# A change to a kernel

A Trainium2 kernel in raw Bass. Each change is traced through the code before it is run; then its result is given, and at the end why.

## The inputs

From the reference program:

~~~python
D_MODEL = 2048
BATCH = 1
SEQ = 256
DEPTH = 1
ATT_HEADS = 16
ATT_KV_HEADS = 4
ATT_HEAD_DIM = 64
ATT_GROUP = ATT_HEADS // ATT_KV_HEADS
WINDOW = 128
ATT_BLOCK = 128
M_HEADS = 4
M_QK_DIM = 128
M_V_DIM = 256
M_CHUNK = 64
CONV_WIDTH = 4
D_FF = 5632
EPS = 1e-6
ATT_Q = ATT_HEADS * ATT_HEAD_DIM
ATT_KV = ATT_KV_HEADS * ATT_HEAD_DIM
M_QK = M_HEADS * M_QK_DIM
M_V = M_HEADS * M_V_DIM
IN_SIZES = (ATT_Q, ATT_KV, ATT_KV, M_QK, M_QK, M_V, M_V, M_HEADS, M_HEADS, D_MODEL, D_MODEL)
D_IN = ATT_Q + 2 * ATT_KV + 2 * M_QK + 2 * M_V + 2 * M_HEADS + 2 * D_MODEL
kernel_name = "hybrid_swa_mlstm_macaron_block"
_drawn_inputs = setup_inputs
def setup_inputs(seed: int = 0) -> dict:
    key = jax.random.key(seed)
    ks = jax.random.split(key, 24)
    Ld = DEPTH
    def nrm(k, shape, scale):
        return jax.random.normal(k, shape, jnp.float32) * scale
    def gain(k, n):
        return 1.0 + 0.02 * jax.random.normal(k, (Ld, n), jnp.float32)
    dsc = D_MODEL ** -0.5
    fsc = D_FF ** -0.5
    return {
        "x": nrm(ks[0], (BATCH, SEQ, D_MODEL), 1.0),
        "ffn1_pre_g": gain(ks[1], D_MODEL),
        "ffn1_wg": nrm(ks[2], (Ld, D_MODEL, D_FF), dsc),
        "ffn1_wu": nrm(ks[3], (Ld, D_MODEL, D_FF), dsc),
        "ffn1_wd": nrm(ks[4], (Ld, D_FF, D_MODEL), fsc),
        "ffn1_post_g": gain(ks[5], D_MODEL),
        "mix_pre_g": gain(ks[6], D_MODEL),
        "w_in": nrm(ks[7], (Ld, D_MODEL, D_IN), dsc),
        "conv_w": nrm(ks[8], (Ld, CONV_WIDTH, 2 * M_QK), CONV_WIDTH ** -0.5),
        "conv_b": nrm(ks[9], (Ld, 2 * M_QK), 0.02),
        "attn_sinks": nrm(ks[10], (Ld, ATT_HEADS), 0.5),
        "m_igate_b": nrm(ks[11], (Ld, M_HEADS), 0.1),
        "m_fgate_b": jnp.linspace(3.0, 6.0, M_HEADS, dtype=jnp.float32)[None, :] + nrm(ks[12], (Ld, M_HEADS), 0.1),
        "m_head_g": gain(ks[13], M_V),
        "w_attn_up": nrm(ks[14], (Ld, ATT_Q, D_MODEL), ATT_Q ** -0.5),
        "w_mlstm_up": nrm(ks[15], (Ld, M_V, D_MODEL), M_V ** -0.5),
        "w_out": nrm(ks[16], (Ld, D_MODEL, D_MODEL), dsc),
        "mix_post_g": gain(ks[17], D_MODEL),
        "ffn2_pre_g": gain(ks[18], D_MODEL),
        "ffn2_wg": nrm(ks[19], (Ld, D_MODEL, D_FF), dsc),
        "ffn2_wu": nrm(ks[20], (Ld, D_MODEL, D_FF), dsc),
        "ffn2_wd": nrm(ks[21], (Ld, D_FF, D_MODEL), fsc),
        "ffn2_post_g": gain(ks[22], D_MODEL),
    }
def setup_inputs(seed=0):
    import zlib
    import numpy as np
    out = dict(_drawn_inputs(seed))
    spreads = {}
    factors = {'ffn1_pre_g': 2.901,
     'ffn1_post_g': 4.286,
     'conv_b': 5.032,
     'm_igate_b': 64.0,
     'm_head_g': 12.284,
     'mix_post_g': 11.02,
     'ffn2_pre_g': 19.41,
     'ffn2_post_g': 34.702,
     'attn_sinks': 5.657}
    for name, (base, spread) in spreads.items():
        noise = np.random.default_rng([zlib.crc32(name.encode()), seed]).standard_normal(out[name].shape)
        drawn = base * np.exp(spread * noise) if base else spread * noise
        out[name] = __import__('jax').numpy.asarray(drawn.astype(out[name].dtype))
    for name, factor in factors.items():
        out[name] = (out[name] * factor).astype(out[name].dtype)
    return out
~~~

## The kernel

This version passes the check below. Parts that the changes do not touch are left out, as marked.

~~~python
from contextlib import ExitStack
import numpy as np
import concourse.bass as bass
from concourse import mybir
F32 = mybir.dt.float32
F32R = mybir.dt.float32r
ALU = mybir.AluOpType
ACT = mybir.ActivationFunctionType
AX = mybir.AxisListType
P = 128
EPS = 1e-6
MASKED = -1e30
def hybrid_layer(nc: bass.Bass, x, ffn1_pre_g, ffn1_wg, ffn1_wu, ffn1_wd, ffn1_post_g, mix_pre_g,
# ... lines 14 to 16 left out
    _, SEQ, D = x.shape
    F = ffn1_wg.shape[2]
    NT = SEQ // P
    ND = D // P
    NF = F // P
    COLS = 512
    NCB = D // COLS
# ... lines 24 to 29 left out
    MQK = conv_w.shape[2] // 2
# ... lines 31 to 36 left out
    RAW = 4
    SPL = 4
    KC = 4
    BLOCK_CHUNKS = ND // KC
    NFB = F // COLS
# ... lines 42 to 51 left out
    OFF_GM = OFF_GA + D
    IN_BLOCKS = ([("k", 0, OFF_K)] + [("q", j, j * COLS) for j in range(2)]
                 + [("mqk", 0, OFF_MQ), ("mqk", 1, OFF_MK)]
                 + [("mv", j, OFF_MV + j * COLS) for j in range(2)]
                 + [("mo", j, OFF_MO + j * COLS) for j in range(2)]
                 + [("ga", j, OFF_GA + j * COLS) for j in range(4)]
                 + [("gm", j, OFF_GM + j * COLS) for j in range(4)])
# ... lines 59 to 63 left out
    C_DOWN = [C_UP[0] + UP_CHUNKS, 0]
    C_MIX = C_DOWN[0] + NF
    C_OUT = C_MIX + END_SLOT // 2
    C_UP[1] = C_OUT + ND
    C_DOWN[1] = C_UP[1] + UP_CHUNKS
# ... lines 69 to 74 stand in the diff
    LAST_QUAD = [(q, half) for half in range(2) for q in range(RAW)]
    Y_END = [2 * (C_DOWN[0] + NF), 2 * (C_OUT + ND), 2 * (C_DOWN[1] + NF)]
    assert all(c % RAW == 0 for c in C_UP + C_DOWN + [C_MIX, C_OUT])
    T_DOWN = [0, NF + ND]
# ... lines 79 to 97 left out
    def group_at(s, offset):
        g, rest = divmod(s - G0 - offset, 8)
        return g if rest == 0 and 0 <= g < NG else None
    ctx = ExitStack()
    with ctx:
        def sb(name, shape, dt=F32, where=ctx):
            return where.enter_context(nc.sbuf_tensor(name, shape, dt))
        def sem(name):
            return ctx.enter_context(nc.semaphore(name))
# ... lines 107 to 109 left out
        x_hi = sb("x_hi", [P, ND, SEQ], F32R)
        x_lo = sb("x_lo", [P, ND, SEQ], F32R)
        h = sb("h", [P, NT, D])
        gain = sb("gain", [P, D])
        att = gain[:, :].rearrange("p (c t) -> p c t", t=SEQ)
        rows = sb("rows", [P, P])
        cols = sb("cols", [P, P])
        ident = sb("ident", [P, P])
# ... lines 118 to 120 left out
        ones = sb("ones", [P, SEQ])
# ... lines 122 to 125 left out
        wg_raw = sb("wg_raw", [P, ND, 2 * MH])
        wg_hi = sb("wg_hi", [P, ND, 2 * MH], F32R)
        wg_lo = sb("wg_lo", [P, ND, 2 * MH], F32R)
        stat = sb("stat", [P, 64])
# ... lines 130 to 136 stand in the diff
        rs_q = stat[:, 20:22]
        m_stat = sb("m_stat", [P, 64])
        r_col = m_stat[:, 0:8].rearrange("p (t h) -> p t h", t=NT)
# ... lines 140 to 147 left out
        G_PRE = [0, ND, 2 * ND]
        G_TAP = 3 * ND
        G_BIAS = G_TAP + CONV * 2 * MQK // P
        NROWS = G_BIAS + 2 * MQK // P
        with ExitStack() as part:
# ... lines 153 to 158 stand in the diff
            smo = sb("smo", [P, NT, MV], F32, part)
            y = sb("y", [P, NT, D], F32, part)
            gm = sb("gm", [P, NCB, NT * COLS], F32, part)
            rows4 = sb("rows4", [MH, 4, SEQ], F32, part)
        conv_out = m_in[:, 0:2 * MH * SEQ].rearrange("p (c t) -> p c t", t=SEQ)
        mval = m_in[:, 2 * MH * SEQ:].rearrange("p (t h d) -> p t h d", t=NT, h=MH)
        y_T = m_in[:, 0:ND * SEQ].rearrange("p (c t) -> p c t", t=SEQ)
        att_qT = attn_in[:, 0:2048].rearrange("p (c t) -> p c t", t=SEQ)
        att_kT = attn_in[:, 2048:3072].rearrange("p (c t) -> p c t", t=SEQ)
# ... lines 168 to 172 left out
        CP = SEQ + CONV - 1
        conv_in = y_flat[:, 0:8 * CP].rearrange("p (c n) -> p c n", n=CP)
        stage = y_flat[:, 8 * CP:8 * CP + NT * COLS].rearrange("p (t n) -> p t n", t=NT)
        probs = gm[:, 0:2, :]
        probs_T = gm[:, 2:4, :]
        m_h = gm[:, 2:4, :]
# ... lines 179 to 184 stand in the diff
        gain_in = sem("gain_in")
        raw_full = [sem(f"raw_full{i}") for i in range(RAW)]
        hi_ready = sem("hi_ready")
        lo_ready = sem("lo_ready")
        w_used = sem("w_used")
        const_step = sem("const_step")
        const_ready = sem("const_ready")
        rows_turned = sem("rows_turned")
        cols_ready = sem("cols_ready")
        h_turned = sem("h_turned")
        x_hi_ready = sem("x_hi_ready")
        x_lo_ready = sem("x_lo_ready")
# ... lines 197 to 203 stand in the diff
        y_squared = sem("y_squared")
# ... lines 205 to 210 stand in the diff
        hid_a = sem("hid_a")
        hid_v = sem("hid_v")
        act_step = sem("act_step")
# ... lines 214 to 269 left out
        def src_tile(phase, n):
            return hid[:, n, :] if phase != "out" else y_T[:, n, :]
        block = ctx.enter_context(nc.Block())
        @block.sync
        def _(sp):
            def load_x(cb):
                c = slice(cb * COLS, (cb + 1) * COLS)
                sp.dma_start(h[:, :, c], x[0].rearrange("(t p) d -> p t d", p=P)[:, :, c]).then_inc(x_in[cb], 16)
            def load(c, slot, src, shape, first=False, after_rows=False):
                if after_rows:
                    sp.wait_ge(lo_ready, 2 * (c - slot) - RAW + 1 + slot)
                elif not first:
                    sp.wait_ge(lo_ready, 2 * c - 2 * RAW + 2)
# ... lines 283 to 285 left out
                sp.dma_start(dst, src).then_inc(raw_full[slot], 16)
            def by_columns(w, k0, col):
                return w.rearrange("(k p) n -> p k n", p=P)[:, k0:k0 + KC, bass.ds(col, COLS)]
            def up_block(e, i, col, first=False):
                for n, w in enumerate((WG[e], WU[e])):
                    for q in range(BLOCK_CHUNKS):
                        j = n * BLOCK_CHUNKS + q
                        if first and e == 0 and j < NCB:
                            load_x(CBO[j])
                        load(C_UP[e] + i * 2 * BLOCK_CHUNKS + j, j % RAW, by_columns(w, KC * CBO[q], col), True,
                             first and j < RAW and e == 0, first and j < RAW and e == 1)
            def by_rows(w, base, n):
# ... lines 298 to 303 stand in the diff
                    up_block(e, i + 1, i * COLS + COLS)
                by_rows(WD[e], C_DOWN[e], NF)
                if e == 0:
                    c = C_MIX
                    for _, _, col in IN_BLOCKS:
                        for q in range(BLOCK_CHUNKS):
                            load(c, c % RAW, by_columns(w_in[0], KC * CBO[q], col), True, after_rows=c < C_MIX + RAW)
                            c += 1
                    for w in (w_attn_up[0], w_mlstm_up[0]):
                        with sp.Fori(0, NCB // 2) as i:
                            for b in range(2):
                                for q in range(UP_BLOCK_CHUNKS):
                                    j = b * UP_BLOCK_CHUNKS + q
                                    load(c + i * 2 * UP_BLOCK_CHUNKS + j, j % RAW,
                                         by_columns(w, KC * q, i * (2 * COLS) + b * COLS), True)
# ... lines 319 to 325 stand in the diff
        @block.gpsimd
        def _(pool):
            steps = [0]
            def step(ins):
                steps[0] += 1
                ins.then_inc(const_step, 1)
                pool.wait_ge(const_step, steps[0])
            step(pool.memset(ident[:, :], 0.0))
            step(pool.affine_select(out=ident[:, :], in_=ident[:, :], compare_op=ALU.not_equal, fill=1.0, base=0,
# ... lines 335 to 340 stand in the diff
                pool.dma_start(gate_b[:, 0:1], m_igate_b.rearrange("a h -> h a")).then_inc(misc_in, 16)
                pool.dma_start(gate_b[:, 1:2], m_fgate_b.rearrange("a h -> h a")).then_inc(misc_in, 16)
            pool.dma_start(sinks[:, :], attn_sinks.to_broadcast([P, HEADS])).then_inc(misc_in, 16)
            pool.dma_start(head_g[:, :], m_head_g.to_broadcast([P, MV])).then_inc(misc_in, 16)
            step(pool.iota(dist[:, :], pattern=[[-1, 2 * P]], base=P, channel_multiplier=1,
                           allow_small_or_imprecise_dtypes=True))
            step(pool.affine_select(out=dist[:, :], in_=dist[:, :], compare_op=ALU.is_ge, fill=-MASKED, base=P,
                                    pattern=[[-1, 2 * P]], channel_multiplier=1))
            step(pool.affine_select(out=dist[:, :], in_=dist[:, :], compare_op=ALU.is_gt, fill=-MASKED, base=0,
                                    pattern=[[1, 2 * P]], channel_multiplier=-1))
            step(pool.memset(future[:, :], 0.0))
            step(pool.affine_select(out=future[:, :], in_=future[:, :], compare_op=ALU.is_ge, fill=MASKED, base=0,
                                    pattern=[[1, P]], channel_multiplier=-1))
            step(pool.memset(sel[:, :, :], 0.0))
            pool.affine_select(out=sel[:, :, :], in_=sel[:, :, :], compare_op=ALU.not_equal, fill=-1.0, base=0,
                               pattern=[[-1, MH], [0, P]], channel_multiplier=1).then_inc(const_ready, 1)
            def inverse_root(ms, dst, wait, count, done):
                pool.wait_ge(wait, count)
# ... lines 359 to 374 stand in the diff
            for b in range(NT):
                inverse_root(ms_m[:, b, :], rs_m[:, b, :], m_ms, b + 1, m_rstd)
            pool.wait_ge(att_split_lo, 4)
# ... lines 378 to 384 stand in the diff
        def _(act):
            steps = [0]
            def step(ins):
                steps[0] += 1
                ins.then_inc(act_step, 1)
                act.wait_ge(act_step, steps[0])
            def split_hi(H, half, slot, hw, raw_wait, first=False):
                if half == 0:
                    act.wait_ge(raw_full[slot], raw_wait)
                if not first:
                    act.wait_ge(w_used, H - SPL + 1)
                act.activation(w_hi[:, hw, :], raw[:, slot, half * HALF:(half + 1) * HALF], ACT.Copy).then_inc(hi_ready, 1)
# ... lines 397 to 403 stand in the diff
                    k = k_tile(u) + kk
                    ins = act.activation(x_hi[:, k, :], ps[:, 6 + u % 2, kk * SEQ:(kk + 1) * SEQ], ACT.Identity,
                                         scale=cols[:, G_PRE[e] + k:G_PRE[e] + k + 1])
                ins.then_inc(x_hi_ready, 1)
            def square_h(e, t):
                if e == 0 and t == 0:
# ... lines 410 to 420 stand in the diff
                    split(u + 2)
                    if u >= ND // 2 - NT:
                        square_h(e, u - (ND // 2 - NT))
            def silu_gate(e, i, base, started):
                act.wait_ge(w_used, 2 * C_UP[e] + i * 4 * BLOCK_CHUNKS + 2 * BLOCK_CHUNKS)
                if started:
                    act.wait_ge(prod_ready, e * NFB + i)
                for t in range(NT):
                    ins = act.activation(silu[:, t, :], ps[:, base + t, :], ACT.Silu, scale=rs_h[:, t:t + 1])
                ins.then_inc(silu_ready, 1)
            def copy_hidden(e, i, base):
                act.wait_ge(prod_turned, e * NFB + i + 1)
                act.activation(hid[:, bass.ds(i * 4, 2), :], ps[:, base, :].rearrange("p (a b) -> p a b", a=2),
                               ACT.Copy).then_inc(hid_a, 1)
            def up_block(e, i, even, first, very_first=False):
                base = 4 if even else 0
                def split(j):
                    H = 2 * C_UP[e] + i * 4 * BLOCK_CHUNKS + j
                    split_hi(H, j % 2, (j // 2) % RAW, j % SPL, (i * 2 + C_UP[e] // RAW + j // 2 // RAW + 1) * 16,
                             very_first and j < SPL)
                if first:
                    begin(e and 2, 2 * C_UP[e], split)
                for j in range(ND // 2 + 2 if first else 0, 4 * BLOCK_CHUNKS):
# ... lines 444 to 449 stand in the diff
                        silu_gate(e, i, base, not first)
            def x_split(T, n, slot, phase):
                act.activation(x_hi[:, slot, :], src_tile(phase, n), ACT.Copy).then_inc(xs_hi_ready, 1)
            def rows_quad(base_c, T0, i, phase, e=None, tail=None, last=False):
                for j, (q, half) in enumerate(LAST_QUAD if last else QUAD):
                    split_hi(2 * base_c + i * 2 * RAW + j, half, q, j % SPL, (i + base_c // RAW + 1) * 16)
                    if half == 0:
# ... lines 457 to 459 left out
                        elif q == 0:
                            act.wait_ge(yt_a, i + 1)
                            act.wait_ge(yt_v, i + 1)
# ... lines 463 to 479 stand in the diff
                    up_block(e, it * 2 + 1, False, False)
                    up_block(e, it * 2 + 2, True, False)
                if e == 0:
                    act.wait_ge(wg_in, 16)
                    act.activation(wg_hi[:, :, :], wg_raw[:, :, :], ACT.Copy).then_inc(wg_hi_ready, 1)
                rows_quad(C_DOWN[e], T_DOWN[e], 0, "down", e,
                          tail=lambda: copy_hidden(e, NFB - 1, 4))
# ... lines 487 to 502 stand in the diff
                bank = 4 + 2 * (b % 2)
                if kind in ("A", "M"):
                    return
                act.wait_ge(w_used, H_MIX + ends(b) + 1)
                if kind == "k":
                    act.wait_ge(ones_v, 2)
                    act.activation(stage[:, 0, :].rearrange("p (h r d) -> p h r d", h=KVH, r=2),
                                   ps[:, bank, 0:ATT_KV].rearrange("p (h r d) -> p h r d", h=KVH, r=1).to_broadcast([P, KVH, 2, HD]),
                                   ACT.Identity, scale=rs_h[:, 0:1])
                    act.activation(att_v[:, 0, :], ps[:, bank, ATT_KV:2 * ATT_KV], ACT.Identity,
                                   scale=rs_h[:, 0:1]).then_inc(ev_a, 1)
                elif kind in ("q", "mqk"):
# ... lines 515 to 517 left out
                    act.activation(stage[:, 0, :], ps[:, bank, :], ACT.Identity,
                                   scale=(rs_q if kind == "q" else rs_h)[:, 0:1]).then_inc(ev_a, 1)
                elif kind == "mv":
                    act.activation(mval[:, 0, 2 * j:2 * j + 2, 0:VD], ps[:, bank, :].rearrange("p (h d) -> p h d", h=2),
                                   ACT.Identity, scale=rs_h[:, 0:1]).then_inc(ev_a, 1)
                else:
                    for t in range(NT):
                        if kind == "mo":
                            dst = smo[:, t, j * COLS:(j + 1) * COLS]
                        elif kind == "ga":
                            dst = y[:, t, j * COLS:(j + 1) * COLS]
                        else:
                            dst = gm[:, j, t * COLS:(t + 1) * COLS]
                        ins = act.activation(dst, ps[:, bank + t, :], ACT.Sigmoid, scale=rs_h[:, t:t + 1])
                    ins.then_inc(ev_a, 1)
            def copy_y(j):
                act.wait_ge(y_turned, j + 1)
                act.activation(y_T[:, 4 * j:4 * j + 2, :], ps[:, Y_BANK[j], :].rearrange("p (a n) -> p a n", a=2),
                               ACT.Copy).then_inc(yt_a, 1)
# ... lines 537 to 542 left out
            def split(s):
                split_static(H_MIX + s)
            begin(1, H_MIX, split)
            act.wait_ge(h_rstd, 2)
            for s in range(END_SLOT):
# ... lines 548 to 561 left out
                if s in TURN_COPY:
                    b = TURN_COPY[s]
                    act.wait_ge(stage_turned, b + 1)
                    act.activation(turned_tile(b, 0), ps[:, 0, :].rearrange("p (a n) -> p a n", a=2),
                                   ACT.Copy).then_inc(turn_a, 1)
# ... lines 567 to 574 left out
                if g is not None:
                    K = P * (g % 2 + 1)
# ... lines 577 to 583 left out
                if g is not None:
                    act.wait_ge(p_turned, g + 1)
                    act.activation(probs_T[:, g % 2, 0:COLS], ps[:, 2, :], ACT.Copy).then_inc(pt_a, 1)
                g = group_at(s, 9)
                if g is not None:
                    j, b = divmod(g, 2)
                    act.wait_ge(pv_done, g + 1)
                    act.activation(att[:, 2 * j:2 * j + 2, b * P:(b + 1) * P],
                                   ps[:, 2, 0:2 * P].rearrange("p (a n) -> p a n", a=2), ACT.Copy).then_inc(pv_out, 1)
# ... lines 593 to 599 left out
                for b in range(NT):
                    if s == 97 + 6 * b:
# ... lines 602 to 608 left out
                        for hd in range(MH):
                            ins = act.activation(gm[:, b, hd * VD:(hd + 1) * VD], m_h[:, b, hd * VD:(hd + 1) * VD], ACT.Square,
                                                 accum_out=sq_m[:, b, hd:hd + 1])
                        ins.then_inc(m_squared, 1)
                if s == 115:
                    act.wait_ge(m_turned, 1)
                    act.activation(m_T[:, 0:4, :], ps[:, 0:2, :].rearrange("p a (c n) -> p (a c) n", c=2),
                                   ACT.Copy).then_inc(mt_a, 1)
                if SPLIT_SLOT <= s < SPLIT_SLOT + 8:
# ... lines 618 to 623 left out
                    act.activation(x_hi[:, k:k + 2, :], src[:, 2 * (q % 4):2 * (q % 4) + 2, :],
                                   ACT.Copy).then_inc(att_split, 1)
                for j in range(NCB - 2):
                    if s == evac_slot(NIN + NCB + j) + 3:
                        copy_y(j)
            copy_y(NCB - 2)
            rows_quad(C_OUT, T_OUT, 0, "out", tail=lambda: copy_y(NCB - 1))
# ... lines 631 to 638 stand in the diff
            def step(ins):
                steps[0] += 1
                ins.then_inc(dve_step, 1)
                dve.wait_ge(dve_step, steps[0])
            def split_lo(H, half, slot, hw):
                dve.wait_ge(hi_ready, H + 1)
                dve.tensor_tensor(w_lo[:, hw, :], raw[:, slot, half * HALF:(half + 1) * HALF],
                                  w_hi[:, hw, :].bitcast(F32), ALU.subtract).then_inc(lo_ready, 1)
            def turn_in_pair(e, u):
                dve.wait_ge(x_hi_ready, e * ND // 2 + u + 1)
                for kk in range(2):
                    k = k_tile(u) + kk
                    ins = dve.scalar_tensor_tensor(out=x_lo[:, k, :], in0=ps[:, 6 + u % 2, kk * SEQ:(kk + 1) * SEQ],
                                                   scalar=cols[:, G_PRE[e] + k:G_PRE[e] + k + 1],
                                                   in1=x_hi[:, k, :].bitcast(F32), op0=ALU.mult, op1=ALU.subtract)
                ins.then_inc(x_lo_ready, 1)
# ... lines 655 to 686 stand in the diff
                dve.wait_ge(silu_ready, e * NFB + i + 1)
                if not first:
                    dve.wait_ge(prod_turned, e * NFB + i)
                for t in range(NT):
                    ins = dve.scalar_tensor_tensor(out=prod[:, t, :], in0=ps[:, base + 2 + t, :],
                                                   scalar=rs_h[:, t:t + 1], in1=silu[:, t, :],
                                                   op0=ALU.mult, op1=ALU.mult)
                ins.then_inc(prod_ready, 1)
            def copy_hidden(e, i, base):
                dve.wait_ge(prod_turned, e * NFB + i + 1)
                dve.tensor_copy(hid[:, bass.ds(i * 4 + 2, 2), :],
                                ps[:, base + 1, :].rearrange("p (a b) -> p a b", a=2)).then_inc(hid_v, 1)
            def up_block(e, i, even, first):
                base = 4 if even else 0
                def split(j):
                    split_lo(2 * C_UP[e] + i * 4 * BLOCK_CHUNKS + j, j % 2, (j // 2) % RAW, j % SPL)
                if first:
                    begin(e and 2, split, 1.0)
                for j in range(ND // 2 if first else 0, 4 * BLOCK_CHUNKS):
                    split(j)
                    if j == 2 and not first:
                        gated(e, i - 1, 4 - base, first=isinstance(i, int) and i == 1)
                    if j == 7 and not first:
                        copy_hidden(e, i - 1, 4 - base)
            def rows_quad(base_c, T0, i, phase, e=None, tail=(), last=False):
                for j, (q, half) in enumerate(LAST_QUAD if last else QUAD):
                    split_lo(2 * base_c + i * 2 * RAW + j, half, q, j % SPL)
                    if half == 0:
# ... lines 715 to 736 left out
            def split(s):
                split_lo(H_MIX + s, s % 2, (s // 2) % RAW, s % SPL)
            begin(1, split, 0.5)
            dve.wait_ge(h_rstd, 2)
            dve.tensor_scalar(rs_q, rs_h, HD ** -0.5, None, ALU.mult).then_inc(q_scale, 1)
            dve.wait_ge(q_scale, 1)
            def evacuate(b):
                kind, j = kinds[b], IN_BLOCKS[b][1] if b < NIN else (b - NIN) % NCB
                bank = 4 + 2 * (b % 2)
                if kind in ("mo", "ga", "gm"):
                    return
                dve.wait_ge(w_used, H_MIX + ends(b) + 1)
                if kind == "k":
# ... lines 750 to 753 left out
                    dve.tensor_scalar(att_v[:, 1, :], ps[:, bank + 1, ATT_KV:2 * ATT_KV], rs_h[:, 1:2], None,
                                      ALU.mult).then_inc(ev_v, 1)
                elif kind in ("q", "mqk"):
                    dve.wait_ge(stage_turned, b)
                    dve.tensor_scalar(stage[:, 1, :], ps[:, bank + 1, :], (rs_q if kind == "q" else rs_h)[:, 1:2],
                                      None, ALU.mult).then_inc(ev_v, 1)
                elif kind == "mv":
                    dve.tensor_scalar(mval[:, 1, 2 * j:2 * j + 2, 0:VD], ps[:, bank + 1, :].rearrange("p (h d) -> p h d", h=2),
                                      rs_h[:, 1:2], None, ALU.mult).then_inc(ev_v, 1)
# ... lines 763 to 789 left out
            for s in range(END_SLOT):
# ... lines 791 to 805 left out
                if s == 19:
# ... lines 807 to 813 left out
                    dve.tensor_tensor(l_m, F_, f_R, ALU.add).then_inc(rows_ready, 1)
# ... lines 815 to 839 left out
                if g is not None:
                    j, b = divmod(g, 2)
                    K = P * (b + 1)
                    st = a_stat[:, g % 2]
                    dve.wait_ge(scored, g + 1)
                    for hh in range(GROUP):
                        slope = float(np.exp2(np.float32(-8.0 * (GROUP * j + hh + 1) / HEADS)))
                        off = (hh // 2) * K
# ... lines 848 to 858 left out
                if g is not None:
                    K = P * (g % 2 + 1)
# ... lines 861 to 865 left out
                    dve.tensor_tensor(pv, pv, st[:, 7, :].rearrange("p (h k) -> p h k", k=1).to_broadcast([P, GROUP, K]),
                                      ALU.mult).then_inc(normed, 1)
                g = group_at(s, 7)
                if g is not None and g % 2:
                    dve.wait_ge(p_turned, g + 1)
                    dve.tensor_copy(probs_T[:, g % 2, COLS:2 * COLS], ps[:, 3, :]).then_inc(pt_v, 1)
# ... lines 872 to 876 left out
                if s == 87:
# ... lines 878 to 882 left out
                    dve.tensor_tensor(wt[:, :, 2 * P:3 * P], bc[:, :, P:2 * P], fut, ALU.add).then_inc(wt_arg, 1)
# ... lines 884 to 890 left out
                for b in range(NT):
# ... lines 892 to 904 left out
                    if s == 99 + 6 * b:
                        dve.wait_ge(m_squared, b + 1)
                        dve.tensor_scalar(ms_m[:, b, :], sq_m[:, b, :], 1.0 / VD, EPS, ALU.mult, ALU.add).then_inc(m_ms, 1)
                    if s == 101 + 6 * b:
                        dve.wait_ge(m_rstd, b + 1)
                        for hd in range(MH):
                            c = slice(hd * VD, (hd + 1) * VD)
                            ins = dve.scalar_tensor_tensor(out=smo[:, b, c], in0=m_h[:, b, c], scalar=rs_m[:, b, hd:hd + 1],
                                                           in1=smo[:, b, c], op0=ALU.mult, op1=ALU.mult)
# ... lines 914 to 929 left out
            with dve.Fori(1, ND // RAW - 1) as i:
                rows_quad(C_OUT, T_OUT, i, "out")
# ... lines 932 to 939 stand in the diff
                xh = x_hi[:, x_tile, t * P:(t + 1) * P]
                pe.matmul(dst, xh, w_hi[:, w, n0:n0 + COLS], start=start, stop=False)
                pe.matmul(dst, xh, w_lo[:, w, n0:n0 + COLS], start=False, stop=False)
                return pe.matmul(dst, x_lo[:, x_tile, t * P:(t + 1) * P], w_hi[:, w, n0:n0 + COLS], start=False, stop=stop)
            def turn(dst, src):
# ... lines 945 to 951 stand in the diff
                    pe.wait_ge(x_lo_ready, e * ND // 2 + u - 1)
                for kk in range(2):
                    for t in range(NT):
                        k = k_tile(u) + kk
                        n = kk * SEQ + t * P
                        ins = turn(ps[:, 6 + u % 2, n:n + P], h[:, t, k * P:(k + 1) * P])
# ... lines 958 to 968 stand in the diff
            def turn_y(j):
                pe.wait_ge(y_ready, j + 1)
# ... lines 971 to 973 left out
                for c in range(4):
                    for t in range(NT):
                        n = (c % 2) * SEQ + t * P
                        ins = turn(ps[:, Y_BANK[j] + c // 2, n:n + P], y[:, t, (4 * j + c) * P:(4 * j + c + 1) * P])
                ins.then_inc(y_turned, 1)
            def turn_hidden(e, i, base):
                pe.wait_ge(prod_ready, e * NFB + i + 1)
                pe.wait_ge(silu_ready, e * NFB + i + 1)
                for a in range(2):
                    for kk in range(2):
                        for t in range(NT):
                            c = (2 * a + kk) * P
                            ins = turn(ps[:, base + a, kk * SEQ + t * P:kk * SEQ + (t + 1) * P], prod[:, t, c:c + P])
# ... lines 987 to 1008 stand in the diff
            def row_half(H, T, slot, w, half, start, stop):
                pe.wait_ge(lo_ready, H + 1)
                pe.wait_ge(xs_lo_ready, T + 1)
                for t in range(NT):
                    for c in range(2):
                        ins = three(ps[:, 4 * half + 2 * c + t, :], slot, t, w, c * COLS, start, stop)
                ins.then_inc(w_used, 1)
            def rows_quad(base_c, T0, i, first, tail=None):
                for j, (q, half) in enumerate(QUAD):
                    if tail and j == 1:
                        tail()
                    row_half(2 * base_c + i * 2 * RAW + j, T0 + i * RAW + q, q, j % SPL, half,
                             first and q == 0, False)
            def last_rows_quad(base_c, T0, i):
                H = 2 * base_c + i * 2 * RAW
                for j, (q, half) in enumerate(LAST_QUAD[:RAW]):
                    row_half(H + j, T0 + i * RAW + q, q, j % SPL, half, False, q == RAW - 1)
                pe.wait_ge(lo_ready, H + 2 * RAW)
                for c in range(2):
                    for t in range(NT):
                        for q in range(RAW):
                            ins = three(ps[:, 4 + 2 * c + t, :], q, t, q, c * COLS, False, q == RAW - 1)
                            if c == t == 1:
                                ins.then_inc(w_used, 1)
                        if not c == t == 1:
                            ins.then_inc(y_bank, 1)
# ... lines 1035 to 1040 left out
            def swiglu(e):
# ... lines 1042 to 1049 left out
                def tail():
                    turn_hidden(e, NFB - 1, 4)
                    pe.wait_ge(hid_a, (e + 1) * NFB)
# ... lines 1053 to 1064 stand in the diff
                        k = k_tile(q) + kk
                        for t in range(NT):
                            dst = ps[:, 2, t * 2 * MH:(t + 1) * 2 * MH]
                            first, last = q == kk == t == 0, q == 7 and kk == t == 1
                            xh = x_hi[:, k, t * P:(t + 1) * P]
                            pe.matmul(dst, xh, wg_hi[:, k, :], start=first, stop=False, skip_group_check=True)
                            pe.matmul(dst, xh, wg_lo[:, k, :], start=False, stop=False, skip_group_check=True)
                            ins = pe.matmul(dst, x_lo[:, k, t * P:(t + 1) * P], wg_hi[:, k, :], start=False, stop=last,
# ... lines 1073 to 1079 stand in the diff
                else:
                    b, q = divmod(s - A_SLOT, 4)
                    b += NIN
                    last, k = q == 3, k_tile(q if s < M_SLOT else 4 + q)
                    if b == NIN:
                        pe.wait_ge(att_split_lo, q + 1)
                    if b == NIN + NCB:
                        pe.wait_ge(att_split_lo, 4 + q + 1)
                if q == 0 and b >= 2:
                    pe.wait_ge(ev_a, act_evacs(b - 2))
                    if dve_evacs(b - 2):
# ... lines 1091 to 1096 stand in the diff
                ins.then_inc(w_used, 1)
                if 4 <= s < 8:
                    gates(s)
            begin(1, in_half)
            for s in range(ND // 2, END_SLOT):
                in_half(s)
                if s == 12:
                    pe.wait_ge(gates_ready, 1)
                    for n in range(2):
                        for t in range(NT):
                            ins = turn(ps[0:MH, 3, n * SEQ + t * P:n * SEQ + (t + 1) * P],
                                       gates_tok[:, t, n * MH:(n + 1) * MH])
                    ins.then_inc(gates_turned, 1)
                if s == 22:
                    pe.wait_ge(rows_ready, 1)
                    for t in range(NT):
                        for n, row in enumerate((0, 2)):
                            c = t * 2 * MH + n * MH
                            ins = pe.transpose(ps[:, 3, c:c + MH], rows4[:, row, t * P:(t + 1) * P], ident[0:MH, 0:MH])
# ... lines 1116 to 1131 left out
                if g is not None:
                    j, b = divmod(g, 2)
                    K = P * (b + 1)
# ... lines 1135 to 1146 left out
                if g is not None:
                    j, b = divmod(g, 2)
                    K = P * (b + 1)
# ... lines 1150 to 1244 left out
~~~

## The check

Each version is built for the chip and then run in the instruction-level simulator with its race detector on. The run must end, and the outputs must be finite and agree with the reference within bounds. A version can fail by a data race, a semaphore race, a deadlock, NaN or inf, wrong values, a read of memory that it has not written, or a refusal by the build. The simulator fills memory that was never written with NaN and refuses most reads of bytes that still belong to an earlier tile. The race detector takes semaphore waits and drains, with what follows from them, as order. Queue order serves between TensorE's matmuls and transposes, except in the row-tile case below; on another engine it does not order a compute instruction's write after an earlier compute instruction's read, whatever the distance. It also counts as data races, when nothing orders them, two engines on one PSUM bank and 32-partition quadrant, reads included; two matmuls from different row tiles of one tiling mode into one bank and quadrant; and two Pool instructions in which different Q7 cores both read or both write the same 16 partitions, the cores being counted from each operand's start partition. A wait on an engine's compute instruction covers its earlier compute instructions. Most reads of SBUF or PSUM bytes last written under another tensor's name are refused, padding included.

## Change 1, to the kernel above

~~~diff
--- before.py
+++ after.py
@@ -69,6 +69,8 @@
     H_MIX = 2 * C_MIX
     CBO = (3, 2, 0, 1)
     assert NCB == BLOCK_CHUNKS == 4
+    PIECES = 2 + NCB - 1
+    POOL_PIECES = NCB - 1
     def k_tile(q):
         return KC * CBO[q // 2] + 2 * (q % 2)
     QUAD = [(q, half) for q in range(RAW) for half in range(2)]
@@ -130,7 +132,6 @@
         sq_y = stat[:, 0:8].rearrange("p (t c) -> p t c", t=NT)
         ms_y = stat[:, 8:10]
         rs_y = stat[:, 10:12]
-        rs_yh = stat[:, 12:14]
         sq_h = stat[:, 14:16]
         ms_h = stat[:, 16:18]
         rs_h = stat[:, 18:20]
@@ -153,6 +154,8 @@
             hid = sb("hid", [P, NF, SEQ], F32, part)
             silu = sb("silu", [P, NT, COLS], F32, part)
             prod = sb("prod", [P, NT, COLS], F32, part)
+        dropped = hid[:, 0:NT * D // SEQ, :].rearrange("p a b -> p (a b)")
+        z = hid[:, NT * D // SEQ:2 * NT * D // SEQ, :].rearrange("p (a c) b -> p a (c b)", a=NCB * NT)
         with ExitStack() as part:
             attn_in = sb("attn_in", [P, 3584], F32, part)
             m_in = sb("m_in", [P, 2 * MH * SEQ + NT * MH * (VD + 1)], F32, part)
@@ -179,6 +182,7 @@
         m_T = conv_out
         ps = ctx.enter_context(nc.psum_tensor("ps", [P, 8, COLS], F32))
         x_in = [sem(f"x_in{i}") for i in range(NCB)]
+        gain_rows_in = sem("gain_rows_in")
         rows_in = sem("rows_in")
         misc_in = sem("misc_in")
         wg_in = sem("wg_in")
@@ -197,7 +201,7 @@
         xs_hi_ready = sem("xs_hi_ready")
         xs_lo_ready = sem("xs_lo_ready")
         y_bank = sem("y_bank")
-        y_scaled = sem("y_scaled")
+        z_ready = sem("z_ready")
         h_squared = sem("h_squared")
         h_ms = sem("h_ms")
         h_rstd = sem("h_rstd")
@@ -205,6 +209,7 @@
         y_ms = sem("y_ms")
         y_rstd = sem("y_rstd")
         h_ready = sem("h_ready")
+        h_ready_pool = sem("h_ready_pool")
         silu_ready = sem("silu_ready")
         prod_ready = sem("prod_ready")
         prod_turned = sem("prod_turned")
@@ -298,6 +303,7 @@
                 with sp.Fori(0, n // RAW) as i:
                     for q in range(RAW):
                         load(base + i * RAW + q, q, w[bass.ds(i * (RAW * P) + q * P, P), :], False)
+            sp.dma_start(rows[0:ND, :], ffn1_pre_g[0].rearrange("(k p) -> k p", p=P)).then_inc(gain_rows_in, 16)
             for e in range(2):
                 up_block(e, 0, 0, first=True)
                 with sp.Fori(0, NFB - 1) as i:
@@ -319,7 +325,9 @@
                         c += NCB * UP_BLOCK_CHUNKS
                     by_rows(w_out[0], C_OUT, ND)
             for i, cb in enumerate(CBO):
-                sp.wait_ge(h_ready, 2 * NCB + i + 1)
+                sp.wait_ge(h_ready, 2 * PIECES + i + 2)
+                if i:
+                    sp.wait_ge(h_ready_pool, 2 * POOL_PIECES + i)
                 sp.dma_start(out[0].rearrange("(t p) d -> p t d", p=P)[:, :, cb * COLS:(cb + 1) * COLS],
                              h[:, :, cb * COLS:(cb + 1) * COLS]).then_inc(stored, 16)
             sp.wait_ge(stored, 16 * NCB)
@@ -335,6 +343,7 @@
                                     pattern=[[-1, P]], channel_multiplier=1))
             pool.memset(neg_half[:, :], -0.5).then_inc(const_ready, 1)
             pool.memset(ones[:, :], 1.0).then_inc(const_ready, 1)
+            pool.wait_ge(hi_ready, 4)
             pool.dma_start(gain[:, :], ffn1_post_g.to_broadcast([P, D])).then_inc(gain_in, 16)
             with nc.allow_non_contiguous_dma(reason="a few gate columns and biases"):
                 pool.dma_start(wg_raw[:, :, :], w_in[0].rearrange("(k p) n -> p k n", p=P)[:, :, OFF_GATES:OFF_GA]).then_inc(wg_in, 16)
@@ -359,16 +368,18 @@
                 pool.tensor_tensor(dst, ms, neg_half[:, 0:ms.shape[1]], ALU.pow).then_inc(done, 1)
             def post(p):
                 inverse_root(ms_y, rs_y, y_ms, p + 1, y_rstd)
-                for i, cb in enumerate(CBO):
+                pool.wait_ge(y_rstd, p + 1)
+                pool.wait_ge(z_ready, (p + 1) * NCB * NT)
+                for cb in CBO[1:]:
                     c = slice(cb * COLS, (cb + 1) * COLS)
-                    pool.wait_ge(y_scaled, NCB * p + i + 1)
-                    for t in range(NT):
-                        ins = pool.tensor_tensor(h[:, t, c], h[:, t, c], (prod, silu)[i % 2][:, t, :], ALU.add)
-                    ins.then_inc(h_ready, 1)
+                    z_1 = z[:, 2 * cb + 1, :]
+                    step(pool.tensor_scalar(z_1, z_1, rs_y[:, 1:2], None, ALU.mult))
+                    pool.tensor_tensor(h[:, 1, c], z_1, h[:, 1, c], ALU.add).then_inc(h_ready_pool, 1)
             pool.wait_ge(const_ready, 3)
             inverse_root(ms_h, rs_h, h_ms, 1, h_rstd)
             post(0)
-            pool.wait_ge(h_ready, NCB)
+            pool.wait_ge(h_ready, PIECES)
+            pool.wait_ge(h_ready_pool, POOL_PIECES)
             pool.memset(mval[:, :, :, VD:VD + 1], 1.0).then_inc(ones_v, 1)
             pool.memset(conv_in[:, :, 0:CONV - 1], 0.0).then_inc(ones_v, 1)
             inverse_root(ms_h, rs_h, h_ms, 2, h_rstd)
@@ -378,7 +389,7 @@
             pool.dma_start(gain[:, :], mix_post_g.to_broadcast([P, D])).then_inc(gain_in, 16)
             post(1)
             inverse_root(ms_h, rs_h, h_ms, 3, h_rstd)
-            pool.wait_ge(h_ready, 2 * NCB)
+            pool.wait_ge(z_ready, 2 * NCB * NT)
             pool.dma_start(gain[:, :], ffn2_post_g.to_broadcast([P, D])).then_inc(gain_in, 16)
             post(2)
         @block.scalar
@@ -397,7 +408,6 @@
             def split_static(H, first=False):
                 c = H // 2
                 split_hi(H, H % 2, c % RAW, H % SPL, 16 * (c // RAW + 1), first)
-            dropped = hid[:, 0:NT * D // SEQ, :].rearrange("p a b -> p (a b)")
             def turn_in(e, u):
                 act.wait_ge(h_turned, e * ND // 2 + u + 1)
                 for kk in range(2):
@@ -410,11 +420,27 @@
                     for cb in range(NCB):
                         act.wait_ge(x_in[cb], 16)
                 if e and t == 0:
-                    act.wait_ge(h_ready, e * NCB)
+                    act.wait_ge(h_ready, e * PIECES)
+                    act.wait_ge(h_ready_pool, e * POOL_PIECES)
                 act.activation(dropped[:, t * D:(t + 1) * D], h[:, t, :], ACT.Square,
                                accum_out=sq_h[:, t:t + 1]).then_inc(h_squared, 1)
+            def squares_of_y(p, before_last=None):
+                for bank in range(NCB * NT):
+                    if bank == 0:
+                        act.wait_ge(w_used, Y_END[p] - RAW)
+                    elif bank == NCB * NT - 1:
+                        if before_last:
+                            before_last()
+                        act.wait_ge(w_used, Y_END[p])
+                    elif bank >= NCB:
+                        act.wait_ge(y_bank, 3 * p + bank - NCB + 1)
+                    act.activation(dropped[:, bank * COLS:(bank + 1) * COLS], ps[:, bank, :], ACT.Square,
+                                   accum_out=sq_y[:, bank % NT, bank // NT:bank // NT + 1]).then_inc(y_squared, 1)
             def begin(e, H0, split):
-                split(0)
+                if e:
+                    squares_of_y(e - 1, lambda: split(0))
+                else:
+                    split(0)
                 split(1)
                 for u in range(ND // 2):
                     turn_in(e, u)
@@ -444,6 +470,9 @@
                     split(j)
                     if j == 7 and not first:
                         copy_hidden(e, i - 1, 4 - base)
+                    if j == 9 and first and e == 0:
+                        act.wait_ge(rows_turned, 2)
+                        act.activation(cols[:, ND:NROWS], ps[:, 0, ND:NROWS], ACT.Copy).then_inc(cols_ready, 1)
                     if j == 10:
                         if first:
                             act.wait_ge(h_rstd, e * 2 + 1)
@@ -463,17 +492,6 @@
                         x_split(T0 + i * RAW + q, i * RAW + q, q, phase)
                     if tail and j == 3:
                         tail()
-            def squares_of_y(p):
-                for bank in range(NCB * NT):
-                    if bank == 0:
-                        act.wait_ge(w_used, Y_END[p] - RAW)
-                    elif bank == NCB * NT - 1:
-                        act.wait_ge(w_used, Y_END[p])
-                    elif bank >= NCB:
-                        act.wait_ge(y_bank, 3 * p + bank - NCB + 1)
-                    ins = act.activation(dropped[:, bank * COLS:(bank + 1) * COLS], ps[:, bank, :], ACT.Square,
-                                         accum_out=sq_y[:, bank % NT, bank // NT:bank // NT + 1])
-                ins.then_inc(y_squared, 1)
             def swiglu(e):
                 up_block(e, 0, True, True, very_first=(e == 0))
                 with act.Fori(0, NFB // 2) as it:
@@ -487,16 +505,15 @@
                 with act.Fori(1, NF // RAW - 1) as i:
                     rows_quad(C_DOWN[e], T_DOWN[e], i, "down", e)
                 rows_quad(C_DOWN[e], T_DOWN[e], NF // RAW - 1, "down", e, last=True)
-                squares_of_y(2 * e)
-            n_rows = 0
-            for v in (ffn1_pre_g[0], mix_pre_g[0], ffn2_pre_g[0]):
+            act.wait_ge(rows_turned, 1)
+            act.activation(cols[:, 0:ND], ps[:, 5, 0:ND], ACT.Copy).then_inc(cols_ready, 1)
+            act.wait_ge(cols_ready, 1)
+            n_rows = ND
+            for v in (mix_pre_g[0], ffn2_pre_g[0]):
                 act.dma_start(rows[n_rows:n_rows + ND, :], v.rearrange("(k p) -> k p", p=P)).then_inc(rows_in, 16)
                 n_rows += ND
             act.dma_start(rows[G_TAP:G_BIAS, :], conv_w[0].rearrange("j (k p) -> (j k) p", p=P)).then_inc(rows_in, 16)
             act.dma_start(rows[G_BIAS:NROWS, :], conv_b[0].rearrange("(k p) -> k p", p=P)).then_inc(rows_in, 16)
-            act.wait_ge(rows_turned, 1)
-            act.activation(cols[:, 0:NROWS], ps[:, 5, 0:NROWS], ACT.Copy).then_inc(cols_ready, 1)
-            act.wait_ge(cols_ready, 1)
             swiglu(0)
             def evacuate(b):
                 kind, j = kinds[b], IN_BLOCKS[b][1] if b < NIN else 0
@@ -631,8 +648,8 @@
             with act.Fori(1, ND // RAW - 1) as i:
                 rows_quad(C_OUT, T_OUT, i, "out")
             rows_quad(C_OUT, T_OUT, ND // RAW - 1, "out", last=True)
-            squares_of_y(1)
             swiglu(1)
+            squares_of_y(2)
         @block.vector
         def _(dve):
             steps = [0]
@@ -655,32 +672,47 @@
             def mean_square_h(e):
                 dve.wait_ge(h_squared, 2 * e + 2)
                 dve.tensor_scalar(ms_h, sq_h, 1.0 / D, EPS, ALU.mult, ALU.add).then_inc(h_ms, 1)
-            def scale_y(p, i):
-                cb = CBO[i]
-                if i >= 2:
-                    dve.wait_ge(h_ready, NCB * p + i - 1)
-                for t in range(NT):
-                    ins = dve.scalar_tensor_tensor(out=(prod, silu)[i % 2][:, t, :], in0=ps[:, 2 * cb + t, :],
-                                                   scalar=rs_y[:, t:t + 1], in1=gain[:, cb * COLS:(cb + 1) * COLS],
-                                                   op0=ALU.mult, op1=ALU.mult)
-                ins.then_inc(y_scaled, 1)
-            def norm_y(p, factor):
-                dve.wait_ge(y_squared, p + 1)
+            def gain_y(p, bank):
+                dve.wait_ge(y_squared, p * NCB * NT + bank + 1)
+                c = bank // NT * COLS
+                dve.tensor_tensor(z[:, bank, :], ps[:, bank, :], gain[:, c:c + COLS], ALU.mult).then_inc(z_ready, 1)
+            def norm_y(p, factor, before_last=None):
+                dve.wait_ge(gain_in, 16 * (p + 1))
+                for bank in range(NCB * NT - 1):
+                    gain_y(p, bank)
+                if before_last:
+                    before_last()
+                dve.wait_ge(y_squared, (p + 1) * NCB * NT)
                 step(dve.tensor_reduce(ms_y, sq_y, AX.X, ALU.add))
                 dve.tensor_scalar(ms_y, ms_y, 1.0 / (D * factor * factor), EPS / (factor * factor), ALU.mult,
                                   ALU.add).then_inc(y_ms, 1)
+                gain_y(p, NCB * NT - 1)
+                dve.wait_ge(z_ready, (p + 1) * NCB * NT)
                 dve.wait_ge(y_rstd, p + 1)
-                dve.wait_ge(gain_in, 16 * (p + 1))
+            def add_y(t, c0, n):
+                cb, off = divmod(c0, COLS)
+                return dve.scalar_tensor_tensor(out=h[:, t, c0:c0 + n], in0=z[:, 2 * cb + t, off:off + n],
+                                                scalar=rs_y[:, t:t + 1], in1=h[:, t, c0:c0 + n],
+                                                op0=ALU.mult, op1=ALU.add)
+            def add_first(half):
+                n = COLS // 2
+                for t in range(NT):
+                    ins = add_y(t, CBO[0] * COLS + half * n, n)
+                ins.then_inc(h_ready, 1)
+            def add_block(i):
+                add_y(0, CBO[i] * COLS, COLS).then_inc(h_ready, 1)
             def begin(e, split, factor):
                 if e:
-                    norm_y(e - 1, factor)
-                    scale_y(e - 1, 0)
-                    scale_y(e - 1, 1)
+                    norm_y(e - 1, factor, lambda: split(0))
+                    add_first(0)
+                    add_first(1)
+                    split(1)
                 for u in range(ND // 2):
-                    if e and u in (2, 4):
-                        scale_y(e - 1, 1 + u // 2)
                     turn_in_pair(e, u)
-                    split(u)
+                    if e and u < NCB - 1:
+                        add_block(1 + u)
+                    if not e or u >= 2:
+                        split(u)
                 mean_square_h(e)
             def gated(e, i, base, first=False):
                 dve.wait_ge(w_used, 2 * C_UP[e] + i * 4 * BLOCK_CHUNKS + 4 * BLOCK_CHUNKS)
@@ -932,8 +964,10 @@
             rows_quad(C_OUT, T_OUT, ND // RAW - 1, "out", last=True)
             swiglu(1)
             norm_y(2, 0.5)
-            for i in range(NCB):
-                scale_y(2, i)
+            add_first(0)
+            add_first(1)
+            for i in range(1, NCB):
+                add_block(i)
         @block.tensor
         def _(pe):
             def three(dst, x_tile, t, w, n0, start, stop):
@@ -945,7 +979,10 @@
                 return pe.transpose(dst, src, ident[:, :])
             def turn_h(e, u):
                 if e:
-                    pe.wait_ge(h_ready, (e - 1) * NCB + u // 2 + 1)
+                    i = u // 2
+                    pe.wait_ge(h_ready, (e - 1) * PIECES + (i + 2 if i else u + 1))
+                    if i:
+                        pe.wait_ge(h_ready_pool, (e - 1) * POOL_PIECES + i)
                 elif u % 2 == 0:
                     pe.wait_ge(x_in[CBO[u // 2]], 16)
                 if u >= 2:
@@ -958,11 +995,11 @@
                 ins.then_inc(h_turned, 1)
             def begin(e, halves):
                 turn_h(e, 0)
-                turn_h(e, 1)
-                for j in range(ND // 2):
+                pe.wait_ge(x_lo_ready, e * ND // 2 + 1)
+                halves(0, lambda: turn_h(e, 1))
+                turn_h(e, 2)
+                for j in range(1, ND // 2):
                     pe.wait_ge(x_lo_ready, e * ND // 2 + j + 1)
-                    if e and j == 0:
-                        pe.wait_ge(y_scaled, (e - 1) * NCB + 2)
                     halves(j)
                     if j + 2 < ND // 2:
                         turn_h(e, j + 2)
@@ -987,22 +1024,27 @@
                 ins.then_inc(prod_turned, 1)
             def up_block(e, i, even, first, old):
                 base = 4 if even else 0
-                def halves(j):
+                def halves(j, between=None):
                     n, q = divmod(j, 8)
                     pe.wait_ge(lo_ready, 2 * C_UP[e] + i * 4 * BLOCK_CHUNKS + j + 1)
                     for kk in range(2):
+                        if kk and between:
+                            between()
                         for t in range(NT):
                             ins = three(ps[:, base + 2 * n + t, :], k_tile(q) + kk, t, j % SPL, kk * COLS,
                                         q == kk == 0, q == 7 and kk == 1)
                     ins.then_inc(w_used, 1)
                 if first:
                     begin(e and 2, halves)
+                    if e == 0:
+                        pe.wait_ge(rows_in, 64)
+                        pe.transpose(ps[:, 0, 0:NROWS], rows[0:NROWS, :], ident[0:NROWS, 0:NROWS]).then_inc(rows_turned, 1)
                 for j in range(ND // 2 if first else 0, 4 * BLOCK_CHUNKS):
                     if old and j == 0:
                         pe.wait_ge(hid_a, e * NFB + i - 1)
                         pe.wait_ge(hid_v, e * NFB + i - 1)
-                    if isinstance(i, int) and i == 1 and e and j == 0:
-                        pe.wait_ge(y_scaled, 2 * NCB)
+                    if isinstance(i, int) and i == 1 and e == 0 and j == 0:
+                        pe.wait_ge(cols_ready, 2)
                     halves(j)
                     if j == 4 and not first:
                         turn_hidden(e, i - 1, 4 - base)
@@ -1053,12 +1095,11 @@
                     pe.wait_ge(hid_v, (e + 1) * NFB)
                 by_rows(C_DOWN[e], T_DOWN[e], NF, tail)
             pe.wait_ge(const_step, 2)
-            pe.wait_ge(rows_in, 80)
-            pe.transpose(ps[:, 5, 0:NROWS], rows[0:NROWS, :], ident[0:NROWS, 0:NROWS]).then_inc(rows_turned, 1)
+            pe.wait_ge(gain_rows_in, 16)
+            pe.transpose(ps[:, 5, 0:ND], rows[0:ND, :], ident[0:ND, 0:ND]).then_inc(rows_turned, 1)
             swiglu(0)
             def gates(s):
                 if s == 4:
-                    pe.wait_ge(y_scaled, NCB)
                     pe.wait_ge(wg_lo_ready, 1)
                 for q in (2 * s - 8, 2 * s - 7):
                     for kk in range(2):
@@ -1073,7 +1114,7 @@
                                             skip_group_check=True)
                 if s == 7:
                     ins.then_inc(gates_done, 1)
-            def in_half(s):
+            def in_half(s, between=None):
                 if s < A_SLOT:
                     b, q = divmod(s, 8)
                     last, k = q == 7, k_tile(q)
@@ -1091,6 +1132,8 @@
                         pe.wait_ge(ev_v, dve_evacs(b - 2))
                 pe.wait_ge(lo_ready, H_MIX + s + 1)
                 for kk in range(2):
+                    if kk and between:
+                        between()
                     for t in range(NT):
                         ins = three(ps[:, 4 + 2 * (b % 2) + t, :], k + kk, t, s % SPL, kk * COLS, q == kk == 0,
                                     last and kk == 1)
~~~

### Trace

1. Hunks in order.
- Constants: PIECES = 2+4-1 = 5, POOL_PIECES = 3.
- `rs_yh` is dropped. `dropped` moves out, and `z` is hid tiles 16..31 seen as [P, 8, 512].
- Semaphores: `gain_rows_in`, `h_ready_pool` and `z_ready` are new; `y_scaled` goes.
- SP: loads `rows[0:ND]` and takes new store waits.
- Pool: waits `hi_ready` 4 before the gain DMA; `post` scales and adds t=1 of three column blocks; the waits before the mval memset and the gain reload change.
- ACT: `squares_of_y` moves into `begin` with one increment per bank; a second `cols` copy appears in `up_block` at `j == 9`; the start copies only `cols[:, 0:ND]`.
- DVE: `gain_y`, `add_y`, `add_first` and `add_block` replace `scale_y`.
- PE: `turn_h` waits, `begin` interleaving, a second `rows` transpose into bank 0, a wait on `cols_ready` 2, and `y_scaled` waits removed.

2. Phase-end chain, p=0. ACT squares banks 0..7 with one `y_squared` each. Bank 0 waits `Y_END[p] - RAW`, banks 4..6 wait `y_bank` 1..3, bank 7 waits `Y_END`. PE's `last_rows_quad` gives four `w_used`, then `y_bank` for banks 4, 5, 6, then four `w_used` in bank 7. `gain_y(p, bank)` waits `y_squared` at 8p+bank+1, so DVE reads a bank only after ACT has left it. Could `split(0)` before bank 7 hang? It waits `w_used` at H0-3, with H0 = Y_END. That is the first bank-7 increment (q=0), which also frees w slot 0, and PE needs only last-quad `lo_ready`, which DVE has already issued. DVE's `split(0)` then needs `hi_ready` H0+1, given by ACT before bank 7. The chain moves.

3. z against old bytes. z occupies bytes 16384..32767 of hid; `y_T` lies in m_in at 14336..30719. Could DVE overwrite `y_T` or hid while its own split still reads it? `y_squared` follows `w_used` Y_END-4, and PE's first four last-quad halves each waited `xs_lo_ready` through q=3. DVE's reads are ordered through PE and ACT. z is written and read under hid's name. Pool's memset of mval waits `h_ready` 5 and `h_ready_pool` 3, which covers every z reader. This closes.

4. h pieces. `add_first(0)` covers columns 1536..1791, both t; `k_tile(0)` = 12 reads tiles 12 and 13, the same columns. `turn_h` waits h_ready 1, 2, 3, 3, 4, 4, 5, 5 with pool 0, 0, 1, 1, 2, 2, 3, 3 in the first round. DVE adds t=0 and Pool t=1 of the later blocks, so their writes are disjoint. Pool's in-place scale is waited through `step`. Pool's operands `z_1`, `rs_y` and `h` are all SBUF, which the Trainium skill's PSUM page requires, as GpSimd cannot touch PSUM.

5. `begin` for e≥1. PE: `turn_h(0)`, wait x_lo, half 0 with `turn_h(1)` between kk=0 and kk=1, then `turn_h(2)`. The half writes banks 4 and 5, the turns banks 6 and 7; all eight banks were read by `gain_y` before the first `h_ready`. `turn_h(2)` needs `add_block(1)`, which DVE issues after pair 0, and pair 0 needs only `turn_h(0)`. DVE splits 0, 1, then 2..7, eight in all, matching PE's first eight halves. No cycle appears here, and bank 2 for `gates` is safe for the same reason.

6. Startup of `rows`. SP loads rows 0..15 and PE waits `gain_rows_in` 16, transposes into bank 5, `rows_turned` = 1. ACT copies `cols[:, 0:ND]`, `cols_ready` = 1, then issues four DMAs into rows 16..87 with `rows_in` reaching 64, which is PE's new count. PE's second transpose after `begin` writes bank 0, free because block 0 uses base 4, and raises `rows_turned` to 2.

7. Who brings `cols_ready` to 2? The added ACT lines are `if j == 9 and first and e == 0:` with `act.wait_ge(rows_turned, 2)` and `act.activation(cols[:, ND:NROWS], ...).then_inc(cols_ready, 1)`. They stand in `for j in range(ND // 2 + 2 if first else 0, 4 * BLOCK_CHUNKS):`. With D = 2048, ND = 16 and BLOCK_CHUNKS = 4. For `first` the range is 10..15: the first trip is j=10, a middle trip 13, the last 15. j=9 is not among them. ACT's `begin` runs `split(0)`, `split(1)` and `split(u + 2)` for u=0..7, so j=8 and j=9 are consumed there, and `begin` does not contain the copy. In later blocks j does pass 9, but `first` is False. The DVE and PE loops start at `ND // 2` = 8; only ACT's starts two later. The copy is therefore never issued on any path.

8. Consequence. PE's added lines are `if isinstance(i, int) and i == 1 and e == 0 and j == 0:` and `pe.wait_ge(cols_ready, 2)`. The only printed increments of `cols_ready` are the startup copy and the unreachable one, so it stays at 1. Is block i=1 traced with an integer on PE? PE's `swiglu` body is left out. However, the replaced line used the same test for its wait on `y_scaled`, which guarded real PSUM reuse, and DVE has `first=isinstance(i, int) and i == 1`, so a peeled block 1 is the evident form.

9. What then happens: PE stops at block 1, j=0. ACT finishes block 0's splits up to its `w_used` limit and `silu_gate`, then blocks on `w_used` once it is SPL halves ahead; DVE blocks on `hi_ready` and then SP on `lo_ready`. Pool goes no further than `post(0)`, waiting for `y_ms`. No engine can move. Were block 1 not peeled, the columns `cols[:, 16:88]` would never be written, and `turn_in(1, 0)` would read `cols[:, G_PRE[1] + k]`, starting at column 28: a read of unwritten memory instead.

10. Anything earlier than this? Pool's `hi_ready` 4 is met in ACT's `begin` after u=1, which depends on `const_step` 2, raised earlier by Pool's ident steps. Bank 5 is copied by ACT before PE reuses it, because half 0 waits x_lo, which follows that copy. Nothing fails sooner in printed lines.

11. Weighing. Steps 2 to 6 close. The dead `j == 9` copy is certain on every schedule and leaves PE waiting for a count that nobody supplies, in the second block of the first feed-forward. The forecast is a deadlock. An unwritten `cols` read is the lesser alternative, should the unseen PE loop not peel block 1.

Verdict before the run: it deadlocks (chance of passing: 3 in 100).

### Result

The version deadlocked.

~~~text
DeadlockException: Deadlock detected!
simulate(): machine quiescent with 19 timeline(s) still parked — deadlock:
  core 0 I-151: parked on SemWait { wait: SyncWait { sync_type: semaphore, id: 114, ant_name: Some("lo_ready"), wait_mode: sem_ge_reg, wait_value: None, wait_reg: Some("SP_tmp_148") }, receive_overhead_ns: 0 }
  core 0 I-2608: parked on SemWait { wait: SyncWait { sync_type: semaphore, id: 113, ant_name: Some("hi_ready"), wait_mode: sem_ge_imm, wait_value: Some(21), wait_reg: None }, receive_overhead_ns: 7 }
  core 0 I-4727: parked on SemWait { wait: SyncWait { sync_type: semaphore, id: 119, ant_name: Some("cols_ready"), wait_mode: sem_ge_imm, wait_value: Some(2), wait_reg: None }, receive_overhead_ns: 12 }
[cut]
~~~

## Trying a fix

Step 7 found this fault. The last printed wait, I-4727 on `cols_ready` 2, is PE's; `hi_ready` 21 is DVE's in block 1, j=4, and `lo_ready` is SP's. The cut message hides the rest. The copy needs a reachable trip: `j == 10`, the first one.

~~~diff
--- before.py
+++ after.py
@@ -471,5 +471,5 @@
                     if j == 7 and not first:
                         copy_hidden(e, i - 1, 4 - base)
-                    if j == 9 and first and e == 0:
+                    if j == 10 and first and e == 0:
                         act.wait_ge(rows_turned, 2)
                         act.activation(cols[:, ND:NROWS], ps[:, 0, ND:NROWS], ACT.Copy).then_inc(cols_ready, 1)
~~~

The copy now runs once. Before it, ACT waits for `rows_turned` 2, which PE raises after half 7 and `rows_in` 64; neither needs ACT's half 11, so no cycle arises. `cols_ready` then reaches 2 before PE reuses bank 0. Columns 16 to 87 are written before the second `turn_in`. The new piece counts and the z reuse seem to close. A race or an overlap in the later phases, hidden until now, is the remaining risk. Chance of passing: 88 in 100.

The patched version passed the check.

The run confirms that the wait on `cols_ready` 2 is met and that no later phase fails; the patched version was not run on a chip. The patch cures the fault, since the missing copy is now issued once and `cols[:, ND:NROWS]` gets its data. It moves only the guard and gives up no part of the change. The printed lines show no second place to mend.

## Why change 1 failed

The rule comes from the code: a wait needs an increment that is executed. Before the change, one startup copy filled all of `cols[:, 0:NROWS]` and raised `cols_ready` before `swiglu(0)`, outside any loop guard, and PE had no wait on it before block 1. A chip would hang too; the Trainium skill's page on debugging hangs lists unsatisfiable semaphore waits as a cause.

The trace in hindsight. Step 7 decided it, and it holds. Step 8 has one false phrase: the replaced line "used the same test". It tested `e`, the new one `e == 0`; the `isinstance(i, int) and i == 1` part, on which the argument leans, is indeed shared.

Step 8 also rested on the left-out body of `swiglu` on PE. The message settles that doubt: block 1 is traced with an integer. The unwritten-`cols` alternative of step 9 falls away. The patched version meets no fault in what steps 2 to 6 examine.

To carry over. When an increment is put under an equality test on a loop index, list the trips that the loop takes in that case: a range that starts late because a prologue took the first items can skip the tested value, and its waiter then hangs.
